# A change to a kernel

A Trainium2 kernel in raw Bass. Each change is traced through the code before it is run; then its result is given, and at the end why.

## The inputs

From the reference program:

~~~python
D_MODEL = 1024
BATCH = 1
SEQ = 1024
DEPTH = 1
HEAD_DIM = 64
NSA_HEADS = D_MODEL // (2 * HEAD_DIM)
FOX_HEADS = D_MODEL // (2 * HEAD_DIM)
NSA_KV_HEADS = max(1, NSA_HEADS // 4)
NSA_HPG = NSA_HEADS // NSA_KV_HEADS
NSA_WIDTH = NSA_HEADS * HEAD_DIM
FOX_WIDTH = FOX_HEADS * HEAD_DIM
MIX_WIDTH = NSA_WIDTH + FOX_WIDTH
KV_WIDTH = NSA_KV_HEADS * HEAD_DIM
CMP_BLOCK = 32
CMP_STRIDE = 16
CMP_HIDDEN = 2 * HEAD_DIM
SEL_BLOCK = 64
N_SELECT = 16
WINDOW = 512
NSA_Q_BLOCK = 64
FOX_Q_BLOCK = 128
ROPE_THETA = 500000.0
ROPE_DIM = HEAD_DIM // 4
N_GROUPS = 4
EXPERTS_PER_GROUP = 4
N_EXPERTS = N_GROUPS * EXPERTS_PER_GROUP
TOP_K_IN_GROUP = 2
D_EXPERT = D_MODEL // 2
PLE_DIM = 256
EPS = 1e-6
NEG_INF = -1e30
FORCE_BONUS = 1e4
IN_SPLITS = (NSA_WIDTH, KV_WIDTH, KV_WIDTH, KV_WIDTH, KV_WIDTH, KV_WIDTH, KV_WIDTH,
             3 * NSA_HEADS, FOX_WIDTH, FOX_WIDTH, FOX_WIDTH, FOX_HEADS)
IN_COLS = sum(IN_SPLITS)
kernel_name = 'hymba_nsa_fox_hmoe_layer'
~~~

The reference program's inputs, by name, type and shape:

~~~text
x: float32 [1, 1024, 1024]
p: float32 [1, 1, 1024, 256]
positions: int32 [1, 1024]
g_mix: float32 [1, 1024]
w_in: float32 [1, 1024, 2848]
b_nsa_gate: float32 [1, 24]
b_forget: float32 [1, 8]
pe_cmp_k: float32 [1, 32, 64]
w_cmp_k1: float32 [1, 2048, 128]
w_cmp_k2: float32 [1, 128, 64]
pe_cmp_v: float32 [1, 32, 64]
w_cmp_v1: float32 [1, 2048, 128]
w_cmp_v2: float32 [1, 128, 64]
beta_nsa: float32 [1, 512]
beta_fox: float32 [1, 512]
w_out: float32 [1, 1024, 1024]
g_ffn: float32 [1, 1024]
w_group: float32 [1, 1024, 4]
b_group: float32 [1, 4]
w_router: float32 [1, 1024, 16]
b_router: float32 [1, 16]
w_gate_e: float32 [1, 16, 1024, 512]
w_up_e: float32 [1, 16, 1024, 512]
w_down_e: float32 [1, 16, 512, 1024]
g_ple: float32 [1, 1024]
w_ple_gate: float32 [1, 1024, 1024]
b_ple_gate: float32 [1, 1024]
w_ple_proj: float32 [1, 256, 1024]
g_final: float32 [1024]
~~~

## The kernel

This version passes the check below. Parts that the changes do not touch are left out, as marked.

~~~python
import itertools
from contextlib import ExitStack
import numpy as np
import concourse.bass as bass
from concourse import mybir
F32 = mybir.dt.float32
F32R = mybir.dt.float32r
BF16 = mybir.dt.bfloat16
I32 = mybir.dt.int32
U32 = mybir.dt.uint32
ALU = mybir.AluOpType
ACT = mybir.ActivationFunctionType
X = mybir.AxisListType.X
P = 128
D = 1024
S = 1024
KD = D // P
NT = S // P
HD = 64
NH = 8
# ... lines 21 to 52 left out
R_MIN, R_CUM = HD, HD + 3
def constants():
# ... lines 55 to 83 left out
    for b in range(3):
        c[R_MIN + b, K_ROW + b] = -1.0
# ... lines 86 to 123 left out
def stage_project(nc, a, K, T):
# ... lines 125 to 127 left out
    with Scope(nc, "prj") as sc:
# ... lines 129 to 214 left out
        def stores_before(n):
            return sum(1 for m in range(n % 2, n, 2) if FIXED[m][1] is not None)
        def rope_nth(n):
            return sum(1 for m in range(n) if FIXED[m][2])
# ... lines 219 to 221 left out
        with sc.block() as block:
            @block.sync
            def _(sp):
# ... lines 225 to 257 left out
                for n, cols in enumerate(VCH):
# ... lines 259 to 265 left out
                    if n == 1:
# ... lines 267 to 270 left out
                        for half in range(2):
                            sp.dma_start(k_raw0[half * HD:(half + 1) * HD, :], T["feat"][6, 0:HD, :]).then_inc(T["k_in0"], 16)
                        for half in range(2):
                            sp.dma_start(q_raw0[half * HD:(half + 1) * HD, :], T["feat"][0, 0:HD, :]).then_inc(T["q_in0"], 16)
                    if n == 0:
                        sp.wait_ge(k_roped, 1)
                        for g in range(GROUPS):
                            for half in range(2):
                                sp.dma_start(kc_dup[half * HD:(half + 1) * HD, g, :],
# ... lines 280 to 325 left out
            def _(act):
# ... lines 327 to 405 left out
                for n in range(3):
# ... lines 407 to 411 left out
                    w = sum(x[1] for x in VCH[n])
# ... lines 413 to 429 left out
            def _(dve):
# ... lines 431 to 561 left out
                def v_split(n, part):
                    w = sum(x[1] for x in VCH[n])
# ... lines 564 to 601 left out
                for n in range(3):
                    w = sum(x[1] for x in VCH[n])
# ... lines 604 to 615 left out
            def _(pe):
# ... lines 617 to 703 left out
                for n in range(3):
# ... lines 705 to 709 left out
                    w = sum(x[1] for x in VCH[n])
# ... lines 711 to 722 left out
CAUSAL, NEAR, BLOCKS, FOX = "causal", "near", "blocks", "fox"
LEFT = ([(0, 0, 4)], [(1, 1, 4), (3, 3, 4)], [(2, 2, 4)])
BANKS = {
    CAUSAL: (LEFT, ([(0, 4, 8)], [(1, 4, 8)], [(2, 4, 8)], [(3, 4, 8)], [(4, 4, 8)], [(5, 5, 8), (7, 7, 8)], [(6, 6, 8)])),
    NEAR: (LEFT, ([(3, 4, 8)], [(4, 4, 8)], [(2, 4, 7), (0, 4, 5)], [(5, 5, 8), (7, 7, 8)], [(1, 4, 6), (6, 6, 8)])),
# ... lines 728 to 730 left out
MINIMA = {
    CAUSAL: ([(0, 0, 1, 0), (2, 0, 3, 0)], [(1, 0, 2, 0), (5, 4, 6, 3)], [(3, 0, 4, 0)], [(4, 0, 4, 0)], [(5, 0, 4, 0)],
             [(6, 0, 4, 0)], [(7, 0, 4, 0)], [(4, 4, 5, 3), (6, 4, 7, 3)], [(7, 4, 8, 3)]),
    NEAR: ([(0, 0, 1, 1), (2, 0, 3, 1)], [(1, 0, 2, 1)], [(3, 0, 4, 1)], [(4, 0, 4, 1)], [(5, 1, 5, 1)], [(6, 2, 6, 1)],
           [(7, 3, 7, 1)], [(4, 4, 5, 4), (5, 5, 6, 4), (6, 6, 7, 4), (7, 7, 8, 4)]),
    BLOCKS: ([(q, 0, 1, 2) for q in range(4)], [(q, 0, 1, 2) for q in range(4, 8)]),
}
MINIMA[FOX] = MINIMA[CAUSAL]
M_FAR, M_DIAG, M_CMP = 0, 4, 5
def mask_of(branch, kb, q):
    if branch == BLOCKS:
        return M_CMP + q
    return M_DIAG if q == kb else M_FAR if branch == NEAR and q == kb + WB else None
def stage_attention(nc, a, K, T):
    with Scope(nc, "att") as sc:
        HEADS = 2 * NH
        QS, RAW, ST, MX, PT, TM = 3, 2, 2, 4, 3, 2
        held = [K[n][:, s].rearrange("p k n -> p (k n)") for n in ("w_raw", "w_hi", "w_lo") for s in range(2)]
        k_raw, q_raw = ([first, sc.sb(f"{n}1", [P, S])] for n, first in (("k_raw", held[0]), ("q_raw", held[1])))
        q_one = [held[3], *(sc.sb(f"q_one{s}", [P, S], F32R) for s in range(1, QS))]
        q_two = [sc.sb(f"q_two{s}", [P, S], F32R) for s in range(QS)]
        k_one, k_two, w_one = ([first, sc.sb(f"{n}1", [P, S], F32R)]
                               for n, first in (("k_one", held[5]), ("k_two", held[2]), ("w_one", held[4])))
        w_two = [sc.sb(f"w_two{g}", [P, S], F32R) for g in range(GROUPS)]
        x_one, x_two = (sc.sb(n, [P, S], F32R) for n in ("x_one", "x_two"))
        fox_keys = [(k_one[0], k_two[0], w_one[0]), (x_one, x_two, w_two[0]), (k_one[1], k_two[1], w_one[1])]
        prob = sc.sb("prob", [P, PT, 512])
        mx = [sc.sb(f"mx{s}", [P, NT * 5]) for s in range(2)]
        mT = [sc.sb(f"mT{s}", [3 * NT, P], F32R) for s in range(2)]
        wt = sc.sb("wt", [P, 2, 4])
        tmp = sc.sb("tmp", [P, TM, 4, HD])
        ps_s = sc.ps("ps_s", [P, ST, 512])
        ps_m = sc.ps("ps_m", [P, MX, 512])
        ps_o = sc.ps("ps_o", [P, 2, 512])
        q_in, k_in = [T["q_in0"], sc.sem("q_in1")], [T["k_in0"], sc.sem("k_in1")]
        gk_hi, q_hi, q_lo = (T[n] for n in ("gk_hi", "q_hi", "q_lo"))
        two_in = [sc.sem(f"two_in{s}") for s in range(QS)]
        row_in = [sc.sem(f"row_in{s}") for s in range(QS)]
        row_rest = [sc.sem(f"row_rest{s}") for s in range(QS)]
        key_in = [sc.sem(f"key_in{s}") for s in range(QS)]
        (gk_lo, fk_hi, fk_lo, row_set, third_set, scored, expd, weighed, min_scored, min_taken,
         joined, min_turned, min_copied, o_part, o_made, added, own_dve) = (
            sc.sem(n) for n in ("gk_lo", "fk_hi", "fk_lo", "row_set", "third_set", "scored",
                                "expd", "weighed", "min_scored", "min_taken", "joined", "min_turned", "min_copied",
                                "o_part", "o_made", "added", "own_dve"))
        c = K["c"]
        def branches(i):
            return (CAUSAL, NEAR, BLOCKS) if i < NH else (FOX,)
        units = [(i, br, half) for i in range(HEADS) for br in branches(i) for half in range(2)]
        banks = [(u, n) for u, (i, br, half) in enumerate(units) for n in range(len(BANKS[br][half]))]
        NB = len(banks)
        def pieces(b):
            u, n = banks[b]
            out, at = [], 0
            for kb, qa, qb in BANKS[units[u][1]][units[u][2]][n]:
                out.append((kb, qa, qb, at))
                at += (qb - qa) * P
            return out, at
        def head_of(b):
            return units[banks[b][0]][0]
        bank_end = [sum(1 for b in range(NB) if head_of(b) <= i) for i in range(HEADS)]
        unit_end = [sum(1 for b in range(NB) if banks[b][0] <= u) for u in range(len(units))]
        minima = [[(br, n) for br in branches(i) for n in range(len(MINIMA[br]))] for i in range(HEADS)]
        min_end = [sum(len(m) for m in minima[:i + 1]) for i in range(HEADS)]
        min_first = [e - len(m) for e, m in zip(min_end, minima)]
        now_at, turn_at = [[] for _ in range(NB)], [None] * NB
        for i in range(HEADS - 1):
            first = bank_end[i - 1] if i else 0
            lo, hi = max(0, first - 2), first + (13 if i < NH else 4)
            ahead = 0 if i else MX - 1
            n = len(minima[i + 1]) - ahead
            for x in range(lo, hi):
                now_at[x] += [(i + 1, ahead + m)
                              for m in range(-(-n * (x - lo) // (hi - lo)), -(-n * (x + 1 - lo) // (hi - lo)))]
            turn_at[hi + 1] = i + 1
        def ring_before(kind, i, m):
            order = [("min", k, x) for k in range(HEADS) for x in [*range(len(minima[k])), "rows"]]
            at = order.index((kind, i, m))
            if at < MX:
                return None
            _, k, x = order[at - MX]
            if x == "rows":
                return min_copied, k + 1
            return min_taken, min_first[k] + x + 1
        def place(i, m):
            before = sum(len(minima[k]) + 1 for k in range(i))
# ... lines 817 to 826 stand in the diff
            @block.sync
            def _(sp):
                def load_q(i):
                    h = i % NH
                    row = h // 2 if i < NH else 8 + h // 2
                    for half in range(2):
                        sp.dma_start(q_raw[i % RAW][half * HD:(half + 1) * HD, :],
                                     feat_half(row, h % 2)).then_inc(q_in[i % RAW], 16)
                def load_k(n, row, part):
                    for half in range(2):
                        sp.dma_start(k_raw[n % RAW][half * HD:(half + 1) * HD, :],
                                     feat_half(row, part)).then_inc(k_in[n % RAW], 16)
                def load_raw(i):
                    if i >= RAW:
                        sp.wait_ge(q_lo, i - RAW + 1)
                    load_q(i)
                    if i >= NH:
                        f = i - NH
                        if f >= RAW:
                            sp.wait_ge(fk_lo, f - RAW + 1)
                        else:
                            sp.wait_ge(gk_lo, 3 + f)
                        load_k(i, 12 + f // 2, f % 2)
                def second(i):
                    s = i % QS
                    sp.wait_ge(q_hi, i + 1)
                    sp.dma_start(q_two[s][0:HD, :].bitcast(F32), q_one[s][0:HD, :].bitcast(F32)).then_inc(two_in[s], 16)
                    if i >= NH:
                        f = i - NH
                        one, two, three = fox_keys[f % QS]
                        sp.wait_ge(fk_hi, f + 1)
                        sp.dma_start(three[0:HD, :].bitcast(F32), one[0:HD, :].bitcast(F32)).then_inc(key_in[f % QS], 16)
                        sp.wait_ge(third_set, min(f, QS - 1) + 1)
                        for t in (two, three):
                            sp.dma_start(t[R_CUM:R_CUM + 2, :].bitcast(F32), T["cum"][f]).then_inc(key_in[f % QS], 16)
                def rows(i):
                    sp.wait_ge(min_copied, i + 1)
# ... lines 864 to 870 stand in the diff
                load_q(1)
                second(0)
                for n in range(2):
                    sp.wait_ge(gk_lo, n + 1)
                    load_k(n, 6 + n, 1)
                second(1)
                load_raw(2)
                rows(0)
                w_d = a["w_out"].rearrange("l (k p) n -> (l k) p n", p=P)
                for i in range(HEADS):
                    if i == NH:
                        half = NH * HD
# ... lines 883 to 888 stand in the diff
                    if i + 3 < HEADS:
                        load_raw(i + 3)
                    if i + 2 < HEADS:
                        second(i + 2)
                    if i + 1 < HEADS:
                        rows(i + 1)
            @block.gpsimd
            def _(pool):
                def q_rest(i):
                    pool.wait_ge(q_hi, i + 1)
                    q = q_one[i % QS][HD:P, :]
                    nc.gpsimd.tensor_tensor(q, q_raw[i % RAW][HD:P, :], q.bitcast(F32), ALU.subtract).then_inc(q_lo, 1)
# ... lines 901 to 914 stand in the diff
                    nc.gpsimd.tensor_copy(out[HD:P, :], c[HD:P, K_ROW + col:K_ROW + col + 1].to_broadcast((P - HD, S))
                                          ).then_inc(row_set, 1)
                pattern(0, k_two[0], 0)
                pattern(1, q_two[0], 3)
                pattern(2, w_two[0], 1)
                pattern(3, q_two[1], 3)
                pool.wait_ge(q_lo, 1)
                pool.wait_ge(row_set, 4)
                q_rest(1)
                pattern(4, k_two[1], 0)
                pattern(5, q_two[2], 3)
                pattern(6, w_two[1], 1)
                pattern(7, x_two, 0)
                for n, (hi, lo) in enumerate(((k_one[1], k_two[1]), (w_one[1], w_two[1]))):
                    pool.wait_ge(gk_hi, 3 + n)
                    pool.wait_ge(gk_lo, 2 + n)
                    pool.wait_ge(row_set, 8)
                    nc.gpsimd.tensor_tensor(lo[0:HD, :], k_raw[n][0:HD, :], hi[0:HD, :].bitcast(F32),
                                            ALU.subtract).then_inc(gk_lo, 1)
                def add(u, n):
                    i, br, half = units[u]
                    o = K["o"][:, 4 * half:4 * half + 4, i * HD:(i + 1) * HD]
                    pool.wait_ge(o_part, n + 1)
                    if br == BLOCKS:
                        pool.wait_ge(added, n - 1)
                    nc.gpsimd.tensor_tensor(o, o, tmp[:, n % TM], ALU.add).then_inc(added, 1)
                    pool.wait_ge(added, n + 1)
                def rows_rest(i):
                    pool.wait_ge(min_copied, i + 1)
# ... lines 944 to 966 stand in the diff
                def operands(i, br):
                    g, s = i // (NH // GROUPS), i % QS
                    if br == CAUSAL:
                        return k_one[g], k_two[g], lambda kb: K["vsw"][:, kb, g, :]
                    if br == NEAR:
                        return w_one[g], w_two[g], lambda kb: K["vsw"][:, kb, GROUPS + g, :]
                    if br == BLOCKS:
                        return K["kc_hi"][:, g, :], K["kc_lo"][:, g, :], lambda kb: K["vc"][:, g, :]
                    f = i - NH
                    return fox_keys[f % QS][0], fox_keys[f % QS][1], lambda kb: K["vb"][:, kb, f, :]
                def ready_for_minima(i):
                    pe.wait_ge(q_lo, i + 1)
                    if i == 0:
                        pe.wait_ge(gk_hi, 1)
                    if i == NH // GROUPS:
                        pe.wait_ge(gk_hi, 4)
                    if i >= NH:
                        f = i - NH
                        pe.wait_ge(two_in[i % QS], 16 * (i // QS + 1))
                        pe.wait_ge(key_in[f % QS], 48 * (f // QS + 1))
                        if f < QS:
                            pe.wait_ge(third_set, f + 1)
                def minimum(i, m):
                    br, n = minima[i][m]
                    if m == 0:
                        ready_for_minima(i)
                    if i == 0 and br == NEAR and n == 0:
                        pe.wait_ge(gk_hi, 2)
                    free = ring_before("min", i, m)
                    if free:
                        pe.wait_ge(*free)
                    out, at = ps_m[:, place(i, m), :], 0
                    keys = fox_keys[(i - NH) % QS][2] if br == FOX else operands(i, br)[0]
                    for q, ka, kb, _ in MINIMA[br][n]:
                        lhs = (q_two if br == FOX else q_one)[i % QS][:, q * P:(q + 1) * P]
                        last = nc.tensor.matmul(out[:, at:at + (kb - ka) * P], lhs, keys[:, ka * P:kb * P], start=at == 0,
                                                stop=True, skip_group_check=True)
                        at += (kb - ka) * P
                    last.then_inc(min_scored, 1)
                def turn(i):
                    pe.wait_ge(joined, i + 1)
                    free = ring_before("min", i, "rows")
                    pe.wait_ge(*free)
                    rows = rows_of(i) * NT
                    nc.tensor.transpose(ps_m[0:rows, place(i, "rows"), 0:P],
                                        mx[i % 2][:, 0:rows],
                                        ident).then_inc(min_turned, 1)
                def score(b):
                    i, br, half = units[banks[b][0]]
                    one, two, _ = operands(i, br)
                    first_of_head = b == 0 or head_of(b - 1) != i
                    if i == 0 and br in (CAUSAL, NEAR) and banks[b][1] == 0 and half == 0:
                        pe.wait_ge(gk_lo, 1 if br == CAUSAL else 2)
                        pe.wait_ge(row_set, 4)
                    if i == NH // GROUPS and first_of_head:
                        pe.wait_ge(gk_lo, 4)
                        pe.wait_ge(row_set, 7)
                    if i >= NH and first_of_head:
                        pe.wait_ge(fk_lo, i - NH + 1)
                    if b >= ST:
                        pe.wait_ge(expd, b - ST + 1)
                    out, first, masks = ps_s[:, b % ST, :], True, []
                    parts = pieces(b)[0]
                    for kb, qa, qb, at in parts:
                        nc.tensor.matmul(out[:, at:at + (qb - qa) * P], one[:, kb * P:(kb + 1) * P],
                                         q_one[i % QS][:, qa * P:qb * P], start=first, stop=False, skip_group_check=True)
                        first = False
                        masks += [(at + (q - qa) * P, mask_of(br, kb, q)) for q in range(qa, qb)
                                  if mask_of(br, kb, q) is not None]
                    if first_of_head:
                        pe.wait_ge(two_in[i % QS], 16 * (i // QS + 1))
                        pe.wait_ge(row_in[i % QS], rows_in(i))
                        if i:
                            pe.wait_ge(row_rest[i % QS], rest_in(i))
                    masked = [at for at, _ in masks]
                    for kb, qa, qb, at in parts:
                        own = any(at <= x < at + (qb - qa) * P for x in masked)
                        last = nc.tensor.matmul(out[:, at:at + (qb - qa) * P], two[:, kb * P:(kb + 1) * P],
                                                q_two[i % QS][:, qa * P:qb * P], start=False, stop=not own,
                                                skip_group_check=True)
                    if not masks:
                        last.then_inc(scored, 1)
                    return masks
                def mask_score(b, masks):
                    for at, col in masks:
                        last = nc.tensor.matmul(ps_s[:, b % ST, at:at + P], K["maskb"][:, col * P:(col + 1) * P],
                                                K["identb"][:], start=False, stop=True, skip_group_check=True)
                    if masks:
                        last.then_inc(scored, 1)
                def weigh(b):
                    u = banks[b][0]
                    i, br, half = units[u]
                    value = operands(i, br)[2]
                    first_of_unit = b == 0 or banks[b - 1][0] != u
                    pe.wait_ge(expd, b + 1)
                    if first_of_unit and u >= 2:
                        pe.wait_ge(o_made, u - 1)
                    first, final = first_of_unit, unit_end[u] == b + 1
                    parts = pieces(b)[0]
                    for kb, qa, qb, at in parts:
                        for q in range(qa, qb):
                            end = final and (kb, q) == (parts[-1][0], qb - 1)
                            last = nc.tensor.matmul(ps_o[:, u % 2, (q % 4) * HV:(q % 4 + 1) * HV],
                                                    prob[:, b % PT, at + (q - qa) * P:at + (q - qa + 1) * P], value(kb),
                                                    start=first, stop=end, skip_group_check=True)
                            first = False
                    last.then_inc(weighed, 1)
                for m in range(len(minima[0])):
                    minimum(0, m)
                turn(0)
                for m in range(MX - 1):
                    minimum(1, m)
                mask_score(0, score(0))
                for b in range(NB):
                    left = score(b + 1) if b + 1 < NB else []
                    for k, m in now_at[b]:
                        minimum(k, m)
                    mask_score(b + 1, left)
                    if turn_at[b]:
                        turn(turn_at[b])
                    weigh(b)
            @block.scalar
            def _(act):
                def q_round(i):
                    act.wait_ge(q_in[i % RAW], 32 * (i // RAW + 1))
                    if i >= QS:
                        act.wait_ge(scored, bank_end[i - QS])
                    nc.scalar.activation(q_one[i % QS][:], q_raw[i % RAW][:], ACT.Copy).then_inc(q_hi, 1)
                def group_round(n, out):
                    act.wait_ge(k_in[n % RAW], 32 * (n // RAW + 1))
                    nc.scalar.activation(out[:], k_raw[n % RAW][:], ACT.Copy).then_inc(gk_hi, 1)
                def fox_round(f):
                    act.wait_ge(k_in[f % RAW], 32 * (f // RAW + 3))
                    nc.scalar.activation(fox_keys[f % QS][0][:], k_raw[f % RAW][:], ACT.Copy).then_inc(fk_hi, 1)
                def rows_out(i):
                    act.wait_ge(min_turned, i + 1)
                    if i >= 2:
                        act.wait_ge(row_in[(i - 2) % QS], rows_in(i - 2))
                    if i >= 3:
                        act.wait_ge(row_rest[(i - 2) % QS], rest_in(i - 2))
# ... lines 1107 to 1112 stand in the diff
                    if b >= PT:
                        act.wait_ge(weighed, b - PT + 1)
                    nc.scalar.activation(prob[:, b % PT, 0:w], ps_s[:, b % ST, 0:w], ACT.Exp, scale=-1.0).then_inc(expd, 1)
                group_round(1, w_one[0])
                q_round(1)
                group_round(2, k_one[1])
                group_round(3, w_one[1])
                rows_out(0)
                act.wait_ge(min_copied, 1)
                act.wait_ge(row_set, 2)
                for q in range(NT // 2, NT):
                    act.dma_start(q_two[0][R_MIN:R_MIN + 3, q * P:(q + 1) * P].bitcast(F32),
                                  mT[0][q * 3:(q + 1) * 3, :].bitcast(F32)).then_inc(row_in[0], 16)
                exps(0)
                for b in range(NB):
                    i = head_of(b)
                    j = b - (bank_end[i - 1] if i else 0)
                    if b + 1 < NB:
                        exps(b + 1)
                    if j == 1 and i + 2 < HEADS:
                        q_round(i + 2)
                        if i + 2 >= NH:
                            fox_round(i + 2 - NH)
                    if turn_at[b]:
                        rows_out(turn_at[b])
            @block.vector
            def _(dve):
                own = Tally(own_dve)
                def first_keys(n, one, two):
                    dve.wait_ge(gk_hi, 1 if n == 0 else 2)
                    nc.vector.tensor_tensor(two[0:HD, :], k_raw[n][0:HD, :], one[0:HD, :].bitcast(F32),
                                            ALU.subtract).then_inc(gk_lo, 1)
                def minimum(i, m):
                    br, n = minima[i][m]
                    if m == 0 and i >= 2:
                        dve.wait_ge(min_turned, i - 1)
                    dve.wait_ge(min_scored, min_first[i] + m + 1)
                    at, p, rows = 0, ps_m[:, place(i, m), :], rows_of(i)
                    for q, ka, kb, col in MINIMA[br][n]:
                        w, low = (kb - ka) * P, (q * rows + col if col < 3 else 3 * NT + 2 * q + col - 3)
                        low = mx[i % 2][:, low:low + 1]
                        first, final = mask_of(br, ka, q), mask_of(br, kb - 1, q)
                        if first is None and final is None:
                            last = nc.vector.tensor_reduce(low, p[:, at:at + w], X, ALU.min)
                        else:
                            mask_at = (final + 1) * P - w if final is not None else first * P
                            last = nc.vector.tensor_tensor_reduce(p[:, at:at + w], p[:, at:at + w],
                                                                  K["maskb"][:, mask_at:mask_at + w], 1.0, -2.0 * NEG,
                                                                  ALU.add, ALU.min, low)
                        at += w
                    last.then_inc(min_taken, 1)
                def join(i):
                    dve.wait_ge(min_taken, min_end[i])
                    rows = rows_of(i)
                    cols = min(rows, 2)
                    m = mx[i % 2][:, 0:rows * NT].rearrange("p (q c) -> p q c", c=rows)[:, 4:8, 0:cols]
                    second = mx[i % 2][:, 3 * NT:].rearrange("p (q c) -> p q c", c=2)[:, 4:8, 0:cols]
                    nc.vector.tensor_tensor(m, m, second,
                                            ALU.min).then_inc(joined, 1)
                parts = 0
                def leave(u):
                    nonlocal parts
                    i, br, half = units[u]
                    p = ps_o[:, u % 2, 0:4 * HV].rearrange("p (q d) -> p q d", q=4)
                    w = wt[:, u % 2, :]
                    qs = slice(4 * half, 4 * half + 4)
                    dve.wait_ge(weighed, unit_end[u])
                    own.inc(nc.vector.reciprocal(w, p[:, :, HD]))
                    own.wait(dve)
                    if i < NH:
                        gate = i * 3 + (1 if br == CAUSAL else 2 if br == NEAR else 0)
                        own.inc(nc.vector.tensor_tensor(w, w, K["gate"][:, qs, gate], ALU.mult))
                        own.wait(dve)
                    if br == BLOCKS and half == 0:
                        own.inc(nc.vector.tensor_tensor(w[:, 0:1], w[:, 0:1], c[:, K_VALID:K_VALID + 1], ALU.mult))
                        own.wait(dve)
                    wide = w.unsqueeze(2).to_broadcast((P, 4, HD))
                    if br in (CAUSAL, FOX):
                        nc.vector.tensor_tensor(K["o"][:, qs, i * HD:(i + 1) * HD], p[:, :, 0:HD], wide,
                                                ALU.mult).then_inc(o_made, 1)
# ... lines 1193 to 2276 left out
~~~

## The check

Each version is built for the chip and then run in the instruction-level simulator with its race detector on. The run must end, and the outputs must be finite and agree with the reference within bounds. A version can fail by a data race, a semaphore race, a deadlock, NaN or inf, wrong values, a read of memory that it has not written, or a refusal by the build. The simulator fills memory that was never written with NaN and refuses most reads of bytes that still belong to an earlier tile.

## Change 1, to the kernel above

~~~diff
--- before.py
+++ after.py
@@ -817,10 +817,16 @@
             return (before + (len(minima[i]) if m == "rows" else m)) % MX
         def rows_of(i):
             return 3 if i < NH else 1
+        def sp_rows(i):
+            return NT // 2 if i < NH else 3
+        def act_rows(i):
+            return range(NT // 2, NT) if i == 0 else range(3, 5) if i >= NH else range(0)
+        def pool_rows(i):
+            return range(0) if i == 0 else range(NT // 2, NT) if i < NH else range(5, NT)
         def rows_in(i):
-            return sum(16 * (NT // 2 if k else NT) for k in range(i % QS, i + 1, QS))
+            return sum(16 * (sp_rows(k) + len(act_rows(k))) for k in range(i % QS, i + 1, QS))
         def rest_in(i):
-            return sum(16 * NT // 2 for k in range(i % QS, i + 1, QS) if k)
+            return sum(16 * len(pool_rows(k)) for k in range(i % QS, i + 1, QS))
         def feat_half(row, half):
             return T["feat"][row, half * HD:(half + 1) * HD, :]
         with sc.block() as block:
@@ -864,7 +870,7 @@
                     if i < QS:
                         sp.wait_ge(row_set, 2 * i + 2)
                     rows = rows_of(i)
-                    for q in range(NT // 2):
+                    for q in range(sp_rows(i)):
                         sp.dma_start(q_two[i % QS][R_MIN:R_MIN + rows, q * P:(q + 1) * P].bitcast(F32),
                                      mT[i % 2][q * rows:(q + 1) * rows, :].bitcast(F32)).then_inc(row_in[i % QS], 16)
                 load_k(1, 7, 0)
@@ -883,6 +889,9 @@
                         sp.dma_start(K["cos"][:, 0:half], a["beta_nsa"].to_broadcast((P, half))).then_inc(T["vec_in"], 16)
                         sp.dma_start(K["cos"][:, half:D], a["beta_fox"].to_broadcast((P, half))).then_inc(T["vec_in"], 16)
                         sp.dma_start(K["sin"][:], a["g_ffn"].to_broadcast((P, D))).then_inc(T["vec_in"], 16)
+                    if i > NH:
+                        sp.wait_ge(row_in[i % QS], rows_in(i))
+                        sp.wait_ge(row_rest[i % QS], rest_in(i))
                     if NH < i <= NH + WRING:
                         k = i - NH - 1
                         sp.dma_start(K["w_out"][:, k, :], w_d[k]).then_inc(T["w_out_in"][k], 16)
@@ -901,14 +910,14 @@
                     pool.wait_ge(q_lo, i + 1)
                 def k_rest(f):
                     one, two, three = fox_keys[f % QS]
-                    if f < QS:
-                        pool.wait_ge(scored, bank_end[NH - 1 - QS + f])
-                        nc.gpsimd.memset(three[HD:P, :].bitcast(F32), 0.0).then_inc(third_set, 1)
-                        pool.wait_ge(third_set, f + 1)
                     pool.wait_ge(fk_hi, f + 1)
                     nc.gpsimd.tensor_tensor(two[0:HD, :], k_raw[f % RAW][0:HD, :], one[0:HD, :].bitcast(F32),
                                             ALU.subtract).then_inc(fk_lo, 1)
                     pool.wait_ge(fk_lo, f + 1)
+                def third(f):
+                    pool.wait_ge(scored, unit_end[units.index((NH - QS + f, NEAR, 1))])
+                    nc.gpsimd.memset(fox_keys[f][2][HD:P, :].bitcast(F32), 0.0).then_inc(third_set, 1)
+                    pool.wait_ge(third_set, f + 1)
                 def pattern(n, out, col):
                     if n:
                         pool.wait_ge(row_set, n)
@@ -944,23 +953,25 @@
                     if i < QS:
                         pool.wait_ge(row_set, 2 * i + 2)
                     rows = rows_of(i)
-                    for q in range(NT // 2, NT):
+                    for q in pool_rows(i):
                         pool.dma_start(q_two[i % QS][R_MIN:R_MIN + rows, q * P:(q + 1) * P].bitcast(F32),
                                        mT[i % 2][q * rows:(q + 1) * rows, :].bitcast(F32)).then_inc(row_rest[i % QS], 16)
                 n = 0
                 for i in range(HEADS):
                     if i + 2 < HEADS:
                         q_rest(i + 2)
-                        if i + 2 >= NH:
-                            k_rest(i + 2 - NH)
                     if i >= NH and i + 1 < HEADS:
                         rows_rest(i + 1)
+                    if i + 2 < HEADS and i + 2 >= NH:
+                        k_rest(i + 2 - NH)
                     for u, (head, br, half) in enumerate(units):
                         if head == i and br in (NEAR, BLOCKS):
                             add(u, n)
                             n += 1
                             if br == NEAR and half == 0:
                                 rows_rest(i + 1)
+                            if br == NEAR and half == 1 and i >= NH - QS:
+                                third(i - (NH - QS))
             @block.tensor
             def _(pe):
                 ident = c[:, K_ID:K_ID + P]
@@ -1107,6 +1118,11 @@
                     rows = rows_of(i) * NT
                     nc.scalar.activation(mT[i % 2][0:rows, :], ps_m[0:rows, place(i, "rows"), 0:P],
                                          ACT.Copy).then_inc(min_copied, 1)
+                    if i >= NH:
+                        act.wait_ge(min_copied, i + 1)
+                        for q in act_rows(i):
+                            act.dma_start(q_two[i % QS][R_MIN:R_MIN + 1, q * P:(q + 1) * P].bitcast(F32),
+                                          mT[i % 2][q:q + 1, :].bitcast(F32)).then_inc(row_in[i % QS], 16)
                 def exps(b):
                     w = pieces(b)[1]
                     act.wait_ge(scored, b + 1)
~~~

### Trace

1. Hunks in order.
 - (a) `sp_rows`, `act_rows` and `pool_rows` are new; `rows_in` and `rest_in` are rewritten (counts for `row_in`, `row_rest`).
 - (b) SP `rows` loops over `sp_rows(i)`.
 - (c) SP, for `i > NH`, waits on `row_in` and `row_rest` before the `w_out` load.
 - (d) Pool `k_rest` loses the `scored` wait and the `three` memset; `third(f)` holds them.
 - (e) `rows_rest` loops over `pool_rows(i)`; `k_rest` moves behind `rows_rest`; `third` is called after the NEAR half 1 add of heads 5, 6, 7.
 - (f) ACT `rows_out` issues DMAs from `mT` to `q_two` for `i >= NH`.

2. Coverage of the row copies. Head 0: SP q 0..3, ACT 4..7 (`range(NT // 2, NT)` in the preamble), Pool none, since `rows_rest` is first called with 1. Heads 1..7: SP 0..3, Pool 4..7. Heads 8..15: SP 0..2, ACT 3..4, Pool 5..7. All eight columns are written once per head. In the ACT copy, `rows_of(i)` is 1, so `mT[i % 2][q:q + 1, :]` equals the general slice, and the destination is one row at R_MIN = 64. Shapes are [1,128] on both sides, SBUF to SBUF, without cast.

3. Totals. Slot 0: head 0 gives 16*(4+4)=128, head 3 192, head 6 256, head 9 adds 16*(3+2)=80, giving 336. Increments: 3 by SP, 2 by ACT, agreeing. Slot 2 at head 8: 64+64+80=208. `row_rest` slot 2 at head 8: 64+64+48=176; Pool issues 4, 4, 3 copies. Slot 0 `rest_in(0)` is 0 and head 3 is 64. At the end, head 15 in slot 0: 336+80+80=496 for heads 9, 12, 15. Each wait names the full sum of all copies up to its head, so partial DMA counts cannot stand in unless a later head's copies have begun.

4. Can head i+3's copies meet a wait for head i? For PE the wait sits in `score` at head i's first bank; head i+3 copies need `min_copied` i+4, hence `turn(i+3)`, later in PE's program. For ACT, `rows_out(i+2)` precedes `rows_out(i+3)`. The new SP wait at trip i is the new case: ACT and Pool could in principle run past SP. `rows_out(i+3)` needs `min_turned` i+4, which needs the minima of head i+3; these wait for `two_in[i % QS]`, raised by `second(i+3)`, issued in SP trip i+1, behind SP's wait of trip i. Example i=9: head 12's copies follow `second(12)` in trip 10. No later increment can fill the count.

5. Does the new SP wait close a cycle? Trip 9 waits for 336 on `row_in[0]`. SP's three were issued in trip 8. ACT's two come from `rows_out(9)`; Pool's three from `rows_rest(9)` in Pool trip 8, behind only `q_rest(10)`. That needs `q_hi` 11: ACT `q_round(10)` at head 8, j=1, whose input `load_raw(10)` was SP trip 7. `rows_out(9)` needs `turn(9)` at `turn_at[hi + 1]`, bank 5 of head 8; its minima need `second(9)` (SP trip 7) and `third_set` 2. None needs SP trip 9. ACT also waits there for head 7's copies, issued in SP trip 6 and Pool trip 6. Trip 15 is alike: head 15 copies come from SP trip 14 and Pool trip 14, where no `q_rest` remains.

6. Does moving `k_rest` behind `rows_rest` starve someone? In Pool trip 8, `k_rest(2)` follows `rows_rest(9)`, waiting for `min_copied` 10 around bank 5 of head 8. `fk_lo` 3 is required by `score` at head 10's first bank, and by SP `load_raw(12)` in trip 9. Neither precedes turn(9). Head 9 itself needs `fk_lo` 2, from Pool trip 7. `load_raw(11)` in SP trip 8 waits `fk_lo` 2 and `q_lo` 10, both Pool trip 7. Minima of head 10 start two banks before head 9; `ready_for_minima` asks for `q_lo` 11, `two_in`, `key_in` and `third_set`, not `fk_lo`. Trip 13: `rows_rest(14)` then `k_rest(7)`, the latter needed at head 15. No cycle.

7. The removed wait in `k_rest`: who protects `two[0:HD]`? f=0 writes `k_two[0]`, read by heads 0..3; `fk_hi` 1 follows ACT `q_round(8)`, which waited `scored` to bank_end[5]. f=1 writes `x_two`, whose pattern was Pool's own, waited by `pool.wait_ge(row_set, 8)`. f=2 writes `k_two[1]`, read through head 7; `fk_hi` 3 follows `q_round(10)`, with `scored` bank_end[7]. Protected.

8. `third`: f=0 clears `w_one[0]` in trip 5 and f=1 `w_two[0]` in trip 6; the last readers are group 0, head 3. f=2 clears `w_one[1]`, read by NEAR minima and scores up to head 7. The wait is unit_end of (7, NEAR, 1); those scores stand behind head 7's minima in PE order, and the Trainium skill says matmuls complete in program order. BLOCKS reads `kc_hi`/`kc_lo`. Does an early `third_set` let SP write cum rows of `k_two[1]` too soon? CAUSAL of head 7 precedes NEAR, and `second(10)` also waits `q_hi` 11. Safe. The `three[0:HD]` copy is ordered by `fk_hi`, as in step 7.

9. Is `third` reached in time? SP trip 6 `second(8)` needs `third_set` 1: Pool trip 5. Trip 7 needs 2: Pool trip 6, behind `k_rest(0)`, whose `fk_hi` 1 comes at ACT head 6, j=1 with `load_raw(8)` from SP trip 5. Trip 8 needs 3: Pool trip 7 after the head 7 NEAR add, behind `k_rest(1)`, fed by `load_raw(9)` in SP trip 6. The add waits on `o_part`, from head 7 outputs; on DVE the first head 9 minima, begun two banks before head 8, come before it, but they need `third_set` 2, not 3, and head 10's begin two banks before head 9. The index tuples exist in `units`, and `unit_end` gives a bank count, matching `scored`.

10. ACT copies against other accesses. Source: `act.wait_ge(min_copied, i + 1)` orders its own activation before the DMA. Overwrite of `mT[i % 2]` by `rows_out(i+2)` waits `rows_in(i)` and `rest_in(i)`, now including ACT and Pool shares. Destination: `min_turned` i+1 lies behind head i's FOX minima, which read all of `q_two[i % QS]`, and behind head i-3's scores. Head i-3's row copies were awaited in that head's `score`. Head i's scores wait for the full sum before the second matmul group. In `q_two`, `second(i)` touches partitions 0:64 only. DMA from ACT is HWDGE, legal for a plain copy.

11. The left-out `BANKS[FOX]` and `WRING` lines: the SP wait delays the `w_out` loads, and the rest of SP's trip, behind more completed work, removing no ordering. No space is added.

12. Weighing: no fault follows from the printed lines. The riskiest new access is the ACT DMA from `mT` into `q_two`, closed by the `min_copied` wait before it and the enlarged `rows_in` in `score` and `rows_out`. Next is the clear of `w_one[1]`, closed by the `scored` wait in `third(2)`. The forecast is a pass, with residual doubt about the detector's view of the SP wait in step 4.

Verdict before the run: it passes the check (chance of passing: 86 in 100).

### Result

The version passed the check.

## Why change 1 passed

A near version failed with a data race:

~~~text
RaceCondition: Single-core race (core 0)
READ(att_w_one1) without proper synchronization with prior op WRITE(att_w_one1) which is Pool instruction #118, but this READ is only synchronized with Pool instructions through #113.
Prior Instruction I-2676 :  PL Memset wait:S[att_scored]>=140 out=[dt.float32@att_w_one1_set+65536:[[1024, 64], [1, 1024]]] mode=Const constant=0  update:S[att_third_set]++1
[cut]
~~~

From that version to this one:

~~~diff
--- before.py
+++ after.py
@@ -916,5 +916,5 @@
                     pool.wait_ge(fk_lo, f + 1)
                 def third(f):
-                    pool.wait_ge(scored, bank_end[NH - 1 - QS + f])
+                    pool.wait_ge(scored, unit_end[units.index((NH - QS + f, NEAR, 1))])
                     nc.gpsimd.memset(fox_keys[f][2][HD:P, :].bitcast(F32), 0.0).then_inc(third_set, 1)
                     pool.wait_ge(third_set, f + 1)
@@ -965,6 +965,4 @@
                     if i + 2 < HEADS and i + 2 >= NH:
                         k_rest(i + 2 - NH)
-                    if NH - QS <= i < NH:
-                        third(i - (NH - QS))
                     for u, (head, br, half) in enumerate(units):
                         if head == i and br in (NEAR, BLOCKS):
@@ -973,4 +971,6 @@
                             if br == NEAR and half == 0:
                                 rows_rest(i + 1)
+                            if br == NEAR and half == 1 and i >= NH - QS:
+                                third(i - (NH - QS))
             @block.tensor
             def _(pe):
~~~

The easiest place to break is `third(2)`, which clears rows `HD:P` of `w_one[1]`. Head 7 still reads that buffer in its NEAR scores. `pool.wait_ge(scored, unit_end[units.index((NH - QS + f, NEAR, 1))])` holds the memset until those scores are done.

The near version waited for `bank_end[NH - 1 - QS + f]`, for f=2 `bank_end[6]`. The message's `wait:S[att_scored]>=140` gives 20 banks per head: 10 CAUSAL, 8 NEAR and so 2 BLOCKS. Head 7's NEAR banks are therefore 150 to 157, and the passing wait is 158. At 140 head 7's minima are already done, so the cut READ is likely one of its NEAR score matmuls.

Before change 1 the same `bank_end` wait stood in `k_rest(2)`, in Pool trip 8. `q_rest(10)` came first with its `q_hi` wait, and ACT `q_round(10)` waits for `scored` at `bank_end[7]`. The near version called `third(2)` in trip 7, after `q_rest(9)` and `k_rest(1)` but ahead of the adds, and lost that cover.

The rule comes from the code and the message: the clear must wait for the buffer's last reader. On a chip the cleared rows could spoil head 7's scores (not run).

The trace in hindsight. The forecast was right. Step 8 decided it: it names `w_one[1]`, its NEAR readers up to head 7 and the `unit_end` wait. Step 9 adds that the later clear still reaches SP in time. Recounted: slot 0 of `row_in` goes 128, 192, 256, 336, 416, 496; slot 2 at head 8 is 208, with `row_rest` 176. Step 11 rested on left-out lines. The result settles, for the simulator, the doubt that step 12 keeps about SP's new wait on `row_in`, which step 4 had cleared.

To carry over. When a buffer clear is moved earlier out of a function, list the waits that ran before it at its old place, and check that its own semaphore count covers the last bank that reads the buffer.
